# A change to a kernel

A Trainium2 kernel in raw Bass. Each change is traced through the code before it is run; then its result is given, and at the end why.

## The inputs

From the reference program:

~~~python
D_MODEL = 1024
BATCH = 1
SEQ = 512
DEPTH = 1
HEAD_DIM = 64
N_HEADS_NSA = 8
N_KV_NSA = 2
GROUP_NSA = N_HEADS_NSA // N_KV_NSA
N_HEADS_FOX = 8
MIX_WIDTH = (N_HEADS_NSA + N_HEADS_FOX) * HEAD_DIM
NSA_Q_W = N_HEADS_NSA * HEAD_DIM
NSA_KV_W = N_KV_NSA * HEAD_DIM
FOX_W = N_HEADS_FOX * HEAD_DIM
PROJ_SIZES = (NSA_Q_W, NSA_KV_W, NSA_KV_W, NSA_KV_W, NSA_KV_W, NSA_KV_W, NSA_KV_W,
              3 * N_HEADS_NSA, FOX_W, FOX_W, FOX_W, N_HEADS_FOX)
IN_WIDTH = sum(PROJ_SIZES)
D_FF = 2816
D_PLE = 256
ROPE_THETA = 500000.0
ROT_DIM = HEAD_DIM // 4
CMP_BLOCK = 32
CMP_STRIDE = 16
CMP_HIDDEN = 256
SEL_BLOCK = 64
SEL_TOPK = 16
WINDOW = 512
NSA_Q_BLOCK = 32
FOX_Q_BLOCK = 128
FORCED_SCORE = 1e6
EPS = 1e-6
NEG = -1e30
N_META = 16
HGRN_HEADS = 8
HGRN_EXPAND = 128
HGRN_FDIM = HGRN_HEADS * HGRN_EXPAND
HGRN_VDIM = D_MODEL
HGRN_HEAD_V = HGRN_VDIM // HGRN_HEADS
CONV_DIM = D_MODEL
CONV_WIDTH = 3
FFN_CONV_WIDTH = 3
CHUNK = 64
IN_TOTAL = sum(IN_SIZES)
def setup_inputs(seed=0):
    out = dict(first_inputs(seed))
    for name, value in second_inputs(seed + 1).items():
        if name != "x":
            out[name + "_2"] = value
    return out
def setup_inputs(seed=0):
    import zlib
    import numpy as np
    out = dict(_drawn_inputs(seed))
    spreads = {}
    factors = {'q_norm_nsa': 2.757,
     'k_norm_cmp': 3.819,
     'k_norm_slc': 5.796,
     'k_norm_win': 6.628,
     'cmp_pos_k': 8.0,
     'cmp_pos_v': 3.469,
     'ffn2_norm': 3.491,
     'ple_gate_norm': 6.872,
     'ple_norm': 2.844,
     'lb_param_2': 8.0,
     'attn_norm_w_2': 4.246,
     'hgrn_norm_w_2': 61.747,
     'ffn_norm_w_2': 26.692,
     'ffn_conv_b_2': 40.075,
     'final_norm_w_2': 7.79}
    for name, (base, spread) in spreads.items():
        noise = np.random.default_rng([zlib.crc32(name.encode()), seed]).standard_normal(out[name].shape)
        drawn = base * np.exp(spread * noise) if base else spread * noise
        out[name] = jnp.asarray(drawn.astype(out[name].dtype))
    for name, factor in factors.items():
        out[name] = (out[name] * factor).astype(out[name].dtype)
    return out
~~~

## The kernel

This version passes the check below. Parts that the changes do not touch are left out, as marked.

~~~python
from contextlib import ExitStack
import concourse.bass as bass
from concourse import mybir
F32 = mybir.dt.float32
F32R = mybir.dt.float32r
U8 = mybir.dt.uint8
ACT = mybir.ActivationFunctionType
ALU = mybir.AluOpType
AX_X = mybir.AxisListType.X
P = 128
D = 1024
KD = D // P
S = 512
M = 16
T = M + S
TT = S // P
# ... lines 17 to 19 left out
NH = 8
# ... lines 21 to 26 left out
UNIT = 2048
# ... lines 28 to 32 left out
QA, KC, GA_C, QF, FL_C = 0, 512, 1280, 1304, 2840
U_QA, U_KC, U_VC, U_KS, U_VS, U_KW, U_VW, U_QF, U_KF, U_VF = 0, 4, 5, 6, 7, 8, 9, 10, 14, 18
U_N = 22
# ... lines 36 to 38 left out
W_DN1 = W_UP1 + 22
W_IN1 = W_DN1 + 11
W_OUT1 = W_IN1 + 12
W_UP2 = W_OUT1 + 4
W_DN2 = W_UP2 + 22
W_PLG = W_DN2 + 11
W_PLP = W_PLG + 4
W_IN2 = W_PLP + 1
W_OUT2 = W_IN2 + 36
W_UP3 = W_OUT2 + 4
# ... lines 49 to 54 stand in the diff
     ("out_norm_nsa", 4), ("out_norm_fox", 4), ("attn_norm_w_2", 8), ("ffn_norm_w_2", 8),
     ("ffn_conv_b_2", 22), ("hgrn_norm_w_2", 1)],
# ... lines 57 to 60 left out
NROWS = [sum(n for _, n in r) for r in ROWS]
NROWS[2] += len(HEAD_ROWS)
def column(name, c=0):
    for t, rows in enumerate(ROWS):
        at = 0
# ... lines 66 to 68 left out
            at += k
        if t == 2:
# ... lines 71 to 77 stand in the diff
FOX_STEPS = [(hh, i, 0) for hh in range(4) for i in range(TT)]
STEPS = 2 * len(NSA_STEPS) + 2 * len(FOX_STEPS)
# ... lines 80 to 100 left out
LEVEL_SEQ = level_sequence()
# ... lines 102 to 107 left out
def build(nc, a, out):
    ctx = ExitStack()
    with ctx:
# ... lines 111 to 117 left out
        def at(name, shape, off, dt=F32):
            return nc.alloc_sbuf_tensor_at(name, shape, dt, offset=base + off)
        def sb(name, shape, dt=F32):
            n = 1 if dt == U8 else 4
            for x in shape[1:]:
                n *= x
            return at(name, shape, area(n), dt)
        h = sb("h", [P, KD, T])
        XN = area(2 * KD * T * 4)
        xh = at("xh", [P, KD, T], XN, F32R)
        xl = at("xl", [P, KD, T], XN + KD * T * 4, F32R)
        raw = sb("raw", [P, 2, UNIT])
        whi = sb("whi", [P, 2, UNIT], F32R)
        wlo = sb("wlo", [P, 2, UNIT], F32R)
        TMP = area(4 * T * 4)
        tmp = at("tmp", [P, 4, T], TMP)
        ident = sb("ident", [P, P])
        causal = sb("causal", [P, P])
        headones = sb("headones", [P, P])
        rot = sb("rot", [P, P])
# ... lines 138 to 140 left out
        cmpneg = sb("cmpneg", [P, TT, 32])
        cmprow = sb("cmprow", [P, TT])
        levelmask = sb("levelmask", [P, 8, P], U8)
        cols = sb("cols", [P, 3, P])
# ... lines 145 to 151 stand in the diff
        lbt = sb("lbt", [P, 4, 8])
        ttm = sb("ttm", [P, 2, VH, 8])
        AR = area(2 * FT * S * 4)
# ... lines 155 to 161 left out
        R2 = AR + U_N * S * 4
        w1 = at("w1", [P, 2, 16, CH], R2)
        blk = at("blk", [P, 2, 16, NKV, 32], R2 + 32768)
        vtok = at("vtok", [P, TT, 768], R2)
        otok = at("otok", [P, TT, D], R2 + 12288)
        prob = at("prob", [P, 3, S], R2 + 28672)
        probT = at("probT", [P, 3, TT, P], R2 + 34816)
        hid = at("hid", [P, 2, 2, NKV, 32], R2 + 40960)
        kcmp = at("kcmp", [P, 64], R2 + 41984)
# ... lines 171 to 177 stand in the diff
        qst = at("qst", [P, 2, S], XN + 8192)
        cst = at("cst", [8, 4, S], XN + 12288)
        cum = at("cum", [8, S], XN + 20480)
# ... lines 181 to 186 stand in the diff
        eT = at("eT", [P, KD, S], AR + 16384)
        p_tok = at("p_tok", [P, TT, DP], AR + 32768)
# ... lines 189 to 204 left out
        ps = ctx.enter_context(nc.psum_tensor("ps", [P, 8, 512], F32))
        def sem(name):
            return ctx.enter_context(nc.semaphore(name))
        const_in = sem("const_in"); ident_in = sem("ident_in"); levels_in = sem("levels_in"); rows_in = sem("rows_in"); x_in = sem("x_in")
        raw_in = [sem("raw_in0"), sem("raw_in1")]
        cmp_in = sem("cmp_in"); p_in = sem("p_in"); gain_in = sem("gain_in"); stored = sem("stored")
# ... lines 211 to 217 stand in the diff
        acth_done = sem("acth_done"); actl_done = sem("actl_done")
        conv_in = sem("conv_in"); conv_step = sem("conv_step")
        u_ready = sem("u_ready"); gatep_done = sem("gatep_done")
        usq = sem("usq"); ussq = sem("ussq"); ustd = sem("ustd"); urstd = sem("urstd")
        urb = sem("urb"); unorm = sem("unorm"); urot = sem("urot"); rope_step = sem("rope_step")
# ... lines 223 to 229 stand in the diff
        o_step = sem("o_step"); o_done = sem("o_done")
        osq_done = sem("osq_done"); ostd = sem("ostd"); orstd = sem("orstd"); oscaled = sem("oscaled")
        otr = sem("otr")
        pT_done = sem("pT_done"); pT_cp = sem("pT_cp"); ph_ready = sem("ph_ready"); pl_ready = sem("pl_ready")
        gate_ready = sem("gate_ready"); e_mm = sem("e_mm"); e_ready = sem("e_ready")
        sig_done = sem("sig_done"); p2_step = sem("p2_step"); p2_free = sem("p2_free")
        lev_cp = sem("lev_cp"); hsq = sem("hsq"); hssq = sem("hssq"); hstd = sem("hstd"); hrstd = sem("hrstd")
        hrb = sem("hrb"); h2_step = sem("h2_step")
        vev = sem("vev"); k_ready = sem("k_ready"); az = sem("az")
        lev_mm = sem("lev_mm"); lev_sel = sem("lev_sel"); lev_up = sem("lev_up")
        amx_mm = sem("amx_mm"); amx_cp = sem("amx_cp"); o2_mm = sem("o2_mm"); o2_cp = sem("o2_cp")
        fT = sem("fT"); fsq = sem("fsq"); fstd = sem("fstd"); frstd = sem("frstd"); f_ready = sem("f_ready")
# ... lines 242 to 247 left out
        WHOLE = [(M, S, 0)]
        BOTH = [(0, HB, 0), (HB, HB, 1)]
        CONV = [(M - 4, 258, 0), (M + 254, 258, 1)]
        SSQ, RB = 5, 6
# ... lines 252 to 256 left out
        def _(sp):
            def const(dst, src):
                sp.dma_start(dst, src).then_inc(const_in, 16)
# ... lines 260 to 263 left out
            sp.dma_start(levels_f[:], a["k_levels"]).then_inc(levels_in, 16)
            for t, rows in enumerate(ROWS):
                r = 0
                for name, n in rows:
                    src = a[name]
                    for _ in range(len(src.shape) - 1):
                        src = src.flatten_outer_dims() if len(src.shape) > 2 else src
                    if len(src.shape) == 2:
                        src = src.rearrange("a b -> (a b)")
                    sp.dma_start(rows_t[r:r + n, t, :], src.rearrange("(a b) -> a b", b=P)).then_inc(rows_in, 16)
                    r += n
            for name in HEAD_ROWS:
                for half in range(2):
                    sp.dma_start(rows_t[r:r + 1, 2, half * HD:(half + 1) * HD], a[name]).then_inc(rows_in, 16)
                r += 1
            const(causal[:], a["k_causal"])
            const(headones[:], a["k_headones"])
            const(rot[:], a["k_rot"])
            const(cosb[:], a["k_cos"])
# ... lines 283 to 289 stand in the diff
                sp.dma_start(w_view(raw, slot, kt), src).then_inc(raw_in[slot], 16)
            def col_unit(name):
# ... lines 292 to 309 left out
            def square(first, name):
                w = col_unit(name)
                s = first % 2
                with sp.Fori(0, 2) as i:
                    for e in range(2):
                        load(first + 2 * i + e, (s + e) % 2, KD, w((2 * i + e) * UC))
            up(W_UP1, "ffn1_wg", "ffn1_wu")
            down(W_DN1, "ffn1_wd")
            w = col_unit("w_in")
            s = W_IN1 % 2
            with sp.Fori(0, 2) as i:
                for e in range(2):
# ... lines 322 to 331 stand in the diff
            sp.wait_ge(h_ready, 2 * KD)
            for n, name in enumerate(("cmp_k_w1", "cmp_v_w1")):
                sp.dma_start(w1[:, n], a[name][0].rearrange("(k p) n -> p k n", p=P)).then_inc(cmp_in, 16)
            for n, name in enumerate(("cmp_k_w2", "cmp_v_w2")):
                sp.dma_start(w2[:, n], a[name][0].rearrange("(k p) n -> p k n", p=P)).then_inc(cmp_in, 16)
            square(W_OUT1, "w_out")
            up(W_UP2, "ffn2_wg", "ffn2_wu")
            down(W_DN2, "ffn2_wd")
            sp.wait_ge(h_ready, 4 * KD)
            sp.dma_start(p_tok[:], a["p"][0, 0].rearrange("(i p) n -> p i n", p=P)).then_inc(p_in, 16)
            square(W_PLG, "ple_w_gate")
            load(W_PLP, W_PLP % 2, 2, a["ple_w_proj"][0].rearrange("(k p) n -> p k n", p=P))
            w = col_unit("w_in_2")
            s = W_IN2 % 2
            for n, (c0, c1) in enumerate(((C_Q, C_F), (C_G, C_GA), (C_C, C_X), (C_B, C_GB))):
                with sp.Fori(0, 4) as i:
                    load(W_IN2 + 8 * n + 2 * i, s, KD, w(c0 + i * UC))
                    load(W_IN2 + 8 * n + 2 * i + 1, 1 - s, KD, w(c1 + i * UC))
            with sp.Fori(0, 2) as i:
                for e in range(2):
                    load(W_IN2 + 32 + 2 * i + e, (s + e) % 2, KD, w(C_V + (2 * i + e) * UC))
            square(W_OUT2, "w_out_2")
# ... lines 354 to 356 left out
            sp.wait_ge(h_ready, 7 * KD)
            sp.dma_start(gainb[:], a["final_norm_w_2"].rearrange("(a n) -> a n", a=1).to_broadcast([P, D])).then_inc(gain_in, 16)
            for i in range(TT):
                sp.wait_ge(f_ready, 2 * (i + 1))
                sp.dma_start(out[0, i * P:(i + 1) * P, :], y_tok[:, i, :]).then_inc(stored, 16)
            sp.wait_ge(stored, 16 * TT)
        @block.gpsimd
        def _(pool):
            nc.gpsimd.memset(ones1[:], 1.0).then_inc(setup, 1)
# ... lines 366 to 369 left out
            def lo(u, slot, n=UNIT):
                pool.wait_ge(hi_ready, u + 1)
                nc.gpsimd.tensor_tensor(wlo[:, slot, 0:n], raw[:, slot, 0:n], whi[:, slot, 0:n].bitcast(F32),
                                        ALU.subtract).then_inc(lo_ready, 1)
            def lo_run(u0, u1):
                s = u0 % 2
                with pool.Fori(0, (u1 - u0) // 2) as i:
                    for e in range(2):
                        lo(u0 + 2 * i + e, (s + e) % 2)
# ... lines 379 to 385 stand in the diff
            def hi(u, slot, landed, used=None, n=UNIT):
                act.wait_ge(raw_in[slot], landed)
                if used is not None:
                    act.wait_ge(tiles_done, used)
                nc.scalar.activation(whi[:, slot, 0:n], raw[:, slot, 0:n], ACT.Copy).then_inc(hi_ready, 1)
# ... lines 391 to 395 left out
            def hi_one(u, n=UNIT):
                if u < W_END:
                    hi(u, u % 2, raw_count(u), used_count(u - 2) if u >= 2 else None, n)
            def squares(m, ready, src, c0):
# ... lines 400 to 408 stand in the diff
            def norm(m, v, w, x_only):
                c0 = M if x_only else 0
                squares(m, lambda n: (h_ready, KD * w + n + 1), lambda n: h[:, n, c0:T], c0)
                for n in range(KD):
                    act.wait_ge(normed, KD * v + n + 1)
                    nc.scalar.activation(xh[:, n, c0:T], tmp[:, n % 4, c0:T], ACT.Copy).then_inc(xh_ready, 1)
            def ffn_up(g, first, conv=False):
                with act.Fori(0, F // UC) as i:
                    t0 = tile0(first) + 4 * i
                    hi_pair(first, i)
                    for j in range(2):
                        act.wait_ge(tiles_done, t0 + j + 1)
                        if conv:
                            nc.scalar.activation(tmp[:, j, M - 4:T].rearrange("p (a b) -> p a b", a=2),
                                                 ps[:, 2 * j:2 * j + 2, 0:258], ACT.Copy).then_inc(conv_in, 1)
                        else:
                            nc.scalar.activation(tmp[:, j, M:T], ps[:, j, :], ACT.Silu).then_inc(gate_done, 1)
# ... lines 426 to 433 left out
            def ffn_down(first):
                with act.Fori(0, 5) as i:
                    hi_pair(first, i)
                hi_one(first + 11)
            def square(first):
                with act.Fori(0, 2) as i:
                    hi_pair(first, i)
            act.wait_ge(setup, 4)
            for t in range(3):
                act.wait_ge(colsT, t + 1)
                nc.scalar.activation(cols[:, t, 0:NROWS[t]], ps[:, t, 0:NROWS[t]], ACT.Copy).then_inc(cols_ready, 1)
            hi_one(0)
            act.wait_ge(tiles_done, 1)
            nc.scalar.activation(h[:, :, 0:M], ps[:, 3, 0:KD * M].rearrange("p (n m) -> p n m", n=KD), ACT.Copy).then_inc(meta_ready, 1)
            for n in range(KD):
                act.wait_ge(xT, n + 1)
                nc.scalar.activation(h[:, n, M:T], ps[:, (n + 4) % 8, :], ACT.Copy).then_inc(h_ready, 1)
# ... lines 451 to 454 left out
            ffn_down(W_DN1)
            norm(1, 1, 1, True)
            t0 = tile0(W_IN1)
            with act.Fori(0, 2) as i:
                hi_pair(W_IN1, i)
# ... lines 460 to 472 stand in the diff
                    act.wait_ge(tiles_done, t0 + 12 + 4 * i + j + 1)
                    nc.scalar.activation(uT[:, bass.ds(U_QF + 4 * i + j, 1), :], ps[:, j:j + 1, :], ACT.Copy).then_inc(u_ready, 1)
            act.wait_ge(u_ready, U_N + 1)
            for n, t in enumerate(NORMED):
                if n >= 4:
                    act.wait_ge(ussq, n - 3)
                nc.scalar.activation(tmp[:, n % 4, 0:S], uT[:, t, :], ACT.Square).then_inc(usq, 1)
            act.wait_ge(ussq, len(NORMED))
            nc.scalar.activation(std[:, 0:112], ps[:, 7, 0:112], ACT.Sqrt, bias=epsc[:, 0:1], scale=1.0 / HD).then_inc(ustd, 1)
            for n, t in enumerate((U_VC, U_KC)):
                if t == U_KC:
                    act.wait_ge(rope_step, 3 * ROPED.index(t) + 3)
                for par in range(2):
                    for g in range(NKV):
# ... lines 487 to 494 stand in the diff
            nc.scalar.activation(flg[:, 0, :], flg[:, 1, :], ACT.Ln, bias=1.0).then_inc(fl_step, 1)
# ... lines 496 to 503 left out
            nc.scalar.activation(kcsq[:], ps[:, 6, 256:320], ACT.Square).then_inc(cmp_sq, 1)
            nc.scalar.activation(vcmp[:], ps[0:32, 6, 320:448].rearrange("p (g d) -> p g d", g=NKV), ACT.Copy).then_inc(cmp_sq, 1)
            act.wait_ge(cmp_mm, 4)
            nc.scalar.activation(kcr[:], ps[:, 6, 448:512], ACT.Sqrt, bias=epsc[:, 0:1], scale=1.0 / HD).then_inc(cmp_sq, 1)
            for n in range(6):
                act.wait_ge(vtr, n + 1)
                nc.scalar.activation(vtok[:, :, n * P:(n + 1) * P], ps[:, 2 + n % 2, :].rearrange("p (i d) -> p i d", i=TT),
                                     ACT.Copy).then_inc(v_ready, 1)
# ... lines 512 to 634 left out
            for n in range(VH):
                act.wait_ge(normed, 6 * KD + n + 1)
                nc.scalar.activation(xh[:, n, :], tmp[:, n % 4, :], ACT.Copy).then_inc(xh_ready, 1)
# ... lines 638 to 641 left out
            for i in range(TT):
                for e in range(2):
# ... lines 644 to 647 left out
                    nc.scalar.activation(tmp[:, 0, 0:S], ps[:, n, :], ACT.Square, accum_out=rstd[:, n:n + 1]).then_inc(fsq, 1)
            act.wait_ge(fsum, 1)
            nc.scalar.activation(std[:, 0:TT], std[:, 8:8 + TT], ACT.Sqrt, bias=epsc[:, 0:1], scale=1.0 / D).then_inc(fstd, 1)
        @block.vector
        def _(dve):
            def split_lo(v, n, c0):
# ... lines 654 to 659 stand in the diff
            def norm(m, v, gain, x_only):
                c0 = M if x_only else 0
                rsqrt(m, 1 if x_only else 0)
                dve.wait_ge(rb_done, m + 1)
                for n in range(KD):
                    if n >= 4:
                        dve.wait_ge(xl_ready, KD * v + n - 3)
                    if x_only:
                        nc.vector.scalar_tensor_tensor(tmp[:, n % 4, M:T], h[:, n, M:T], col(gain, n), ps[:, RB, :],
                                                       ALU.mult, ALU.mult).then_inc(normed, 1)
                    else:
                        nc.vector.scalar_tensor_tensor(halves(tmp[:, n % 4, :]), halves(h[:, n, :]), col(gain, n),
                                                       ps[:, RB:RB + 2, 0:HB], ALU.mult, ALU.mult).then_inc(normed, 1)
# ... lines 673 to 675 left out
            def ffn_up(g, first, conv=False):
                with dve.Fori(0, F // UC) as i:
                    t0 = tile0(first) + 4 * i
                    if conv:
                        for j in range(2):
# ... lines 681 to 686 left out
                            nc.vector.tensor_scalar(y, at_[:, M:T], wc(2), bc, ALU.mult, ALU.add).then_inc(conv_step, 1)
                            dve.wait_ge(conv_step, s0 + 1)
                            nc.vector.scalar_tensor_tensor(y, at_[:, M - 1:T - 1], wc(1), y, ALU.mult, ALU.add).then_inc(conv_step, 1)
                            dve.wait_ge(conv_step, s0 + 2)
                            nc.vector.scalar_tensor_tensor(y, at_[:, M - 2:T - 2], wc(0), y, ALU.mult, ALU.add).then_inc(conv_step, 1)
                    for j in range(2):
                        dve.wait_ge(gate_done, FT * g + 2 * i + j + 1)
                        dve.wait_ge(tiles_done, t0 + 2 + j + 1)
                        nc.vector.tensor_tensor(tmp[:, 2 + j, 0:S], tmp[:, j, M:T], ps[:, 4 + 2 * j if conv else 2 + j, :],
                                                ALU.mult).then_inc(prod_done, 1)
                        dve.wait_ge(acth_done, FT * g + 2 * i + j + 1)
# ... lines 698 to 708 stand in the diff
            t, r = column("lb_param_2")
            l0, l1 = cols[:, t, r:r + 8], cols[:, t, r + 8:r + 16]
# ... lines 711 to 715 left out
            nc.vector.tensor_tensor(lbt[:, 2, :], lbt[:, 0, :], lbt[:, 1, :], ALU.add).then_inc(lb_step, 1)
            dve.wait_ge(lb_step, 3)
            nc.vector.reciprocal(lbt[:, 3, :], lbt[:, 2, :]).then_inc(lb_step, 1)
            dve.wait_ge(lb_step, 4)
# ... lines 720 to 728 stand in the diff
            dve.wait_ge(q_scaled, 2)
            for n, t in enumerate(NORMED):
# ... lines 731 to 735 left out
            for n, t in enumerate(ROPED):
                if t in NORMED:
                    dve.wait_ge(unorm, NORMED.index(t) + 1)
                nc.vector.tensor_tensor(tmp[:, n % 2, 0:S], uT[:, t, :], cosb[:], ALU.mult).then_inc(rope_step, 1)
                dve.wait_ge(urot, n + 1)
                nc.vector.tensor_tensor(tmp[:, 2 + n % 2, 0:S], ps[:, 4 + n % 2, :], sinb[:], ALU.mult).then_inc(rope_step, 1)
# ... lines 742 to 749 stand in the diff
                kind = 1 - n
                dve.wait_ge(blk_cp, 4 * (n + 1))
                t, r = column("cmp_pos_v" if kind else "cmp_pos_k")
                pos = cols[:, t, r:r + 16].unsqueeze(2).to_broadcast([P, 16, NC])
                for g in range(NKV):
                    nc.vector.tensor_tensor(blk[:, kind, :, g, 0:NC], blk[:, kind, :, g, 0:NC], pos, ALU.add).then_inc(blk_ready, 1)
            dve.wait_ge(fl_step, 2)
            nc.vector.scalar_tensor_tensor(flg[:, 1, :], flg[:, 2, :], 0.0, flg[:, 0, :], ALU.min, ALU.subtract).then_inc(fl_v, 1)
            dve.wait_ge(fl_v, 3)
            nc.vector.tensor_tensor_scan(cum[:], ones1[0:8, 0:1].to_broadcast([8, S]), flg[:, 1, :], 0.0,
                                         ALU.mult, ALU.add).then_inc(fl_v, 1)
            dve.wait_ge(cmp_sq, 3)
            nc.vector.reciprocal(kcr[:], kcr[:]).then_inc(cmp_step, 1)
            dve.wait_ge(cmp_step, 1)
# ... lines 764 to 770 stand in the diff
            def attention(n0, steps, fox):
                NS = len(steps)
                with dve.Fori(0, 2) as it:
                    s0 = n0 + NS * it
                    t0 = 3 * n0 + 3 * NS * it
                    if fox:
                        for hh in range(4):
                            nc.vector.tensor_scalar(cst[:, hh, :], cum[:], ident[0:8, bass.ds(4 * it + hh, 1)], None,
                                                    ALU.mult).then_inc(c_staged, 1)
                    for s in range(NS + 2):
# ... lines 781 to 786 left out
                        if s >= 2:
# ... lines 788 to 803 left out
                            else:
                                dve.wait_ge(o_done, s0 + q)
                                nc.vector.scalar_tensor_tensor(o, ps[:, 6 + q % 2, 0:HD], rg, o, ALU.mult, ALU.add).then_inc(o_done, 1)
# ... lines 807 to 809 left out
            nc.vector.reciprocal(rstd[:, 0:8], std[:, 0:8]).then_inc(orstd, 1)
            dve.wait_ge(orstd, 1)
            for n in range(2 * TT):
                o = otok[:, n // 2, n % 2 * S:(n % 2 + 1) * S]
# ... lines 814 to 838 stand in the diff
            def tile_of(buf, i, j):
                return buf[:, bass.ds(2 * i + j, 1), :].rearrange("p a (b c) -> p (a b) c", b=2)
            t2 = [halves(tmp[:, j, :]) for j in range(4)]
            for n in range(4):
                s1 = 4 * (2, 1, 1, 1)[n]
                with dve.Fori(0, 4) as i:
                    t0 = tile0(W_IN2) + 16 * n + 4 * i
                    f0 = P2 + 16 * n + 4 * i
                    if n == 0:
# ... lines 848 to 850 left out
                        for j in range(2):
                            dve.wait_ge(sig_done, 4 * i + j + 3)
                            nc.vector.tensor_scalar(Fg[:, bass.ds(2 * i + j, 1), :], tmp[:, 2 + j:3 + j, :], lb[:, 1, bass.ds(2 * i + j, 1)],
                                                    lb[:, 0, bass.ds(2 * i + j, 1)], ALU.mult, ALU.add).then_inc(p2_free, 1)
# ... lines 855 to 899 left out
            for lv in range(-1, LEVELS):
                while idx < len(LEVEL_SEQ) and LEVEL_SEQ[idx][0] == lv:
                    _, n, bank = LEVEL_SEQ[idx]
# ... lines 903 to 921 left out
                else:
                    src = Tod if lv % 2 else Tev
# ... lines 924 to 943 left out
            nc.vector.reciprocal(rstd[:, 0:40], std[:, 0:40]).then_inc(hrstd, 1)
            for n in range(KD):
# ... lines 946 to 948 left out
                dve.wait_ge(hrb, n + 1)
# ... lines 950 to 953 left out
                nc.vector.tensor_tensor(tmp[:, n % 4, :], tmp[:, n % 4, :], GA[:, n, :], ALU.mult).then_inc(h2_step, 1)
                dve.wait_ge(h2_step, 2 * n + 2)
                nc.vector.tensor_tensor(tmp[:, n % 4, :], tmp[:, n % 4, :], YB[:, n, :], ALU.add).then_inc(normed, 1)
# ... lines 957 to 965 stand in the diff
            dve.wait_ge(fsq, 2 * TT)
            sums = rstd[:, 0:2 * TT].rearrange("p (i e) -> p i e", e=2)
            nc.vector.tensor_tensor(std[:, 8:8 + TT], sums[:, :, 0], sums[:, :, 1], ALU.add).then_inc(fsum, 1)
            dve.wait_ge(fstd, 1)
            nc.vector.reciprocal(rstd[:, 8:8 + TT], std[:, 0:TT]).then_inc(frstd, 1)
# ... lines 971 to 977 left out
        def _(pe):
            mm = nc.tensor.matmul
# ... lines 980 to 989 left out
            X = (xh, xl)
            def pair(u, p, free, ready=None, banks=1, splits=(WHOLE, WHOLE)):
                for half in range(2):
                    pe.wait_ge(lo_ready, u + half + 1)
                    for e in range(2):
                        j = 2 * half + e
# ... lines 996 to 1017 stand in the diff
                    return last
                mm(ps[:, bank, 0:M], colof(0)[0:M].to_broadcast([M, P]), ident[0:M, 0:M], start=True, stop=True)
                for i in range(TT):
                    c = M + i * P
                    while c < M + (i + 1) * P:
                        b = c // HB
                        end = min(M + (i + 1) * P, (b + 1) * HB)
                        at_ = c - M - i * P
                        last = mm(ps[:, bank + b, c - b * HB:end - b * HB], colof(1 + i).to_broadcast([P, P]),
                                  ident[:, at_:at_ + end - c], start=True, stop=True)
                        c = end
                return last
# ... lines 1030 to 1043 left out
            def ffn_down(g, first):
                s = first % 2
                def unit(u, slot, k, start=False, stop=False):
                    pe.wait_ge(lo_ready, u + 1)
                    pe.wait_ge(actl_done, FT * g + k + 2)
                    wh, wl = w_view(whi, slot, 2), w_view(wlo, slot, 2)
                    for n in range(KD):
                        for e in range(2):
                            for q, (w, x) in enumerate(((wh, act_h), (wl, act_h), (wh, act_l))):
                                last = mm(ps[:, (n + 5) % 8, :], w[:, e, n * P:(n + 1) * P],
                                          x[:, bass.ds(k + e, 1), :].rearrange("p a s -> p (a s)"),
                                          start=(start and e == 0 and q == 0), stop=(stop and e == 1 and q == 2))
                        if stop:
                            last.then_inc(tiles_done, 1)
                    if not stop:
                        last.then_inc(tiles_done, 2)
                pe.wait_ge(prod_done, FT * (g + 1))
                unit(first, s, 0, start=True)
                with pe.Fori(0, 4) as i:
                    for e in range(2):
                        unit(first + 1 + 2 * i + e, (s + 1 + e) % 2, 4 * i + 2 + 2 * e)
                unit(first + 9, (s + 9) % 2, 18)
                unit(first + 10, s, 20, stop=True)
            def square(first, v, ready, w, banks=1, splits=(WHOLE, WHOLE)):
                for i in range(2):
                    pair(first + 2 * i, first % 2,
                         (lambda j: pe.wait_ge(ready, w + j + 1)) if i else None, v if i == 0 else None, banks, splits)
            pe.wait_ge(ident_in, 16)
            pe.wait_ge(rows_in, 16 * N_ROWS)
            for t in range(3):
                nc.tensor.transpose(ps[:, t, 0:NROWS[t]], rows_t[0:NROWS[t], t, :], ident[0:NROWS[t], 0:NROWS[t]]).then_inc(colsT, 1)
# ... lines 1075 to 1078 left out
            for n in range(KD):
# ... lines 1080 to 1083 left out
                    pe.wait_ge(meta_ready, 1)
                for i in range(TT):
# ... lines 1086 to 1095 stand in the diff
            pe.wait_ge(lo_ready, W_IN1 + 5)
            for e in range(2):
                pe.wait_ge(u_ready, 4 + e + 1)
# ... lines 1099 to 1111 stand in the diff
                pair(W_IN1 + 6 + 2 * i, s, lambda j: pe.wait_ge(u_ready, 8 + 4 * i + j))
            pe.wait_ge(const_in, 16 * N_CONST)
            two = headones[:, 0:P:HD]
            for n in range(len(NORMED)):
                pe.wait_ge(usq, n + 1)
                for i in range(TT):
                    last = mm(ps[:, 7, 28 * i + 2 * n:28 * i + 2 * n + 2], tmp[:, n % 4, i * P:(i + 1) * P], two, start=True, stop=True)
# ... lines 1119 to 1126 stand in the diff
                    pe.wait_ge(unorm, NORMED.index(t) + 1)
                if n >= 2:
                    pe.wait_ge(rope_step, 3 * n - 4)
                mm(ps[:, 4 + n % 2, :], rot[:], uT[:, t, :], start=True, stop=True).then_inc(urot, 1)
# ... lines 1131 to 1230 left out
            for n in range(KD):
                if n >= 4:
                    pe.wait_ge(normed, 2 * KD + n - 3)
                for i in range(TT):
# ... lines 1235 to 1244 stand in the diff
                for i in range(TT):
                    last = nc.tensor.transpose(ps[:, 4 + e, i * P:(i + 1) * P], p_tok[:, i, e * P:(e + 1) * P], ident[:])
# ... lines 1247 to 1250 left out
            wh, wl = w_view(whi, W_PLP % 2, 2), w_view(wlo, W_PLP % 2, 2)
            for n in range(KD):
                for k in range(2):
                    for q, (w, x) in enumerate(((wh, p_h), (wl, p_h), (wh, p_l))):
# ... lines 1255 to 1262 stand in the diff
                def step(i, ready):
                    pair(W_IN2 + 8 * n + 2 * i, s, lambda j: pe.wait_ge(p2_free, P2 + 16 * n + 4 * i - 4 + need[j]), ready, 2, (BOTH, BOTH))
# ... lines 1265 to 1271 left out
            for u in range(4):
# ... lines 1273 to 1277 left out
                for g in range(TT + 1):
                    c0 = 0 if g == 0 else M + (g - 1) * P
# ... lines 1280 to 1312 left out
            for n in range(VH):
# ... lines 1314 to 1330 left out
                mm(ps[:, 4, n * M:(n + 1) * M], V[0:M, 0, f], Am[:, n, :], start=True, stop=True).then_inc(o2_mm, 1)
            for n in range(VH):
                pe.wait_ge(hsq, n + 1)
                for i in range(TT + 1):
                    c0 = 0 if i == 0 else M + (i - 1) * P
                    last = mm(ps[:, 5, n * 5 + i:n * 5 + i + 1], tmp[:, n % 4, c0:c0 + P], ones1[:], start=True, stop=True)
                last.then_inc(hssq, 1)
            pe.wait_ge(hrstd, 1)
# ... lines 1339 to 1348 stand in the diff
                for e in range(2):
                    n = 2 * i + e
                    pe.wait_ge(h_ready, 7 * KD)
                    for c in range(4):
                        last = nc.tensor.transpose(ps[:, n, c * P:(c + 1) * P], h[:, 4 * e + c, M + i * P:M + (i + 1) * P], ident[:])
                    last.then_inc(fT, 1)
_IN = ["x", "p", "ffn1_norm", "ffn1_wg", "ffn1_wu", "ffn1_wd", "mix_norm", "w_in", "b_forget", "q_norm_nsa",
# ... lines 1356 to 1406 left out
~~~

## The check

Each version is built for the chip and then run in the instruction-level simulator with its race detector on. The run must end, and the outputs must be finite and agree with the reference within bounds. A version can fail by a data race, a semaphore race, a deadlock, NaN or inf, wrong values, a read of memory that it has not written, or a refusal by the build. The simulator fills memory that was never written with NaN and refuses most reads of bytes that still belong to an earlier tile. The race detector takes semaphore waits and drains, with what follows from them, as order. Queue order serves between TensorE's matmuls and transposes, except in the row-tile case below; on another engine it does not order a compute instruction's write after an earlier compute instruction's read, whatever the distance. It also counts as data races, when nothing orders them, two engines on one PSUM bank and 32-partition quadrant, reads included; two matmuls from different row tiles of one tiling mode into one bank and quadrant; and two Pool instructions in which different Q7 cores both read or both write the same 16 partitions, the cores being counted from each operand's start partition. A wait on an engine's compute instruction covers its earlier compute instructions. Most reads of SBUF or PSUM bytes last written under another tensor's name are refused, padding included.

## Change 1, to the kernel above

~~~diff
--- before.py
+++ after.py
@@ -49,6 +49,7 @@
 W_DN3 = W_UP3 + 22
 W_END = W_DN3 + 11
 GATE_UNIT = W_IN1 + 5
+FL0 = 32
 C_Q, C_F, C_V, C_G, C_B, C_C, C_X, C_GA, C_GB = [D * n for n in range(9)]
 ROWS = [
     [("ffn1_norm", 8), ("mix_norm", 8), ("ffn2_norm", 8), ("ple_gate_norm", 8), ("ple_norm", 8),
@@ -71,7 +72,7 @@
             return t, at + HEAD_ROWS.index(name)
     raise KeyError(name)
 def raw_count(u):
-    return 16 * (u // 2 + 1) + (16 if u >= GATE_UNIT and u % 2 == GATE_UNIT % 2 else 0)
+    return 16 * (u // 2 + 1) + (32 if u >= GATE_UNIT and u % 2 == GATE_UNIT % 2 else 0)
 def used_count(u):
     return 1 + 2 * (u + 1) + 6 * sum(u >= w for w in (W_DN1 + 10, W_DN2 + 10, W_PLP, W_DN3 + 10))
 NSA_STEPS = [(hh, i, b) for hh in range(4) for i in range(TT) for b in (0, 1, 2)]
@@ -145,7 +146,7 @@
         ones1 = sb("ones1", [P, 1])
         epsc = sb("epsc", [P, 1])
         negones = sb("negones", [8, P])
-        forget_b = sb("forget_b", [8, 1])
+        forget_b = sb("forget_b", [FL0 + NH, 1])
         std = sb("std", [P, 112])
         rstd = sb("rstd", [P, 112])
         lb = sb("lb", [P, 2, 8])
@@ -171,7 +172,7 @@
         kcsq = at("kcsq", [P, 64], R2 + 42240)
         kcr = at("kcr", [P, 64], R2 + 42496)
         vcmp = at("vcmp", [32, NKV, HD], R2 + 42752)
-        gsig = at("gsig", [P, TT, 32], R2 + 43264)
+        gsig = at("gsig", [P, TT, 24], R2 + 43264)
         w2 = at("w2", [P, 2, 2, HD], R2 + 43776)
         stat = at("stat", [P, 4, 4], R2 + 44800)
         kD = at("kD", [P, 2, NKV, S], XN)
@@ -181,6 +182,7 @@
         flg = at("flg", [8, 3, S], XN + 22528)
         kst = at("kst", [P, 2, S], XN + 22528)
         osq = at("osq", [P, S], XN + 28672)
+        gateT1 = at("gateT1", [FL0 + NH, S], R2 + 28672)
         kcst = at("kcst", [P, 32], XN + 30720)
         vcst = at("vcst", [32, HD], XN + 30848)
         gateT = at("gateT", [P, KD, S], AR)
@@ -211,7 +213,7 @@
         hi_ready = sem("hi_ready"); lo_ready = sem("lo_ready"); tiles_done = sem("tiles_done")
         setup = sem("setup"); colsT = sem("colsT"); cols_ready = sem("cols_ready")
         xT = sem("xT"); meta_ready = sem("meta_ready"); hid_zero = sem("hid_zero"); gc_ready = sem("gc_ready"); e_step = sem("e_step"); fsum = sem("fsum"); lb_step = sem("lb_step"); lb_exp = sem("lb_exp"); q_scaled = sem("q_scaled")
-        h_ready = sem("h_ready"); sq_ready = sem("sq_ready"); ssq_done = sem("ssq_done")
+        h_ready = sem("h_ready"); sq_ready = sem("sq_ready"); sq_added = sem("sq_added"); ssq_done = sem("ssq_done")
         std_ready = sem("std_ready"); rstd_ready = sem("rstd_ready"); rb_done = sem("rb_done")
         normed = sem("normed"); xh_ready = sem("xh_ready"); xl_ready = sem("xl_ready")
         gate_done = sem("gate_done"); prod_done = sem("prod_done")
@@ -223,7 +225,7 @@
         kdup = sem("kdup"); vtr = sem("vtr"); v_ready = sem("v_ready")
         blk_cp = sem("blk_cp"); blk_ready = sem("blk_ready"); hid_mm = sem("hid_mm")
         hid_ready = sem("hid_ready"); cmp_mm = sem("cmp_mm"); cmp_sq = sem("cmp_sq"); cmp_step = sem("cmp_step")
-        g_ready = sem("g_ready"); fl_mm = sem("fl_mm"); fl_step = sem("fl_step"); fl_v = sem("fl_v")
+        g_ready = sem("g_ready"); gate_mm = sem("gate_mm"); fl_step = sem("fl_step"); fl_v = sem("fl_v")
         q_staged = sem("q_staged"); c_staged = sem("c_staged")
         score_done = sem("score_done"); nmax_done = sem("nmax_done"); exp_done = sem("exp_done")
         trans_done = sem("trans_done"); ptev_done = sem("ptev_done"); pv_done = sem("pv_done")
@@ -283,7 +285,7 @@
             const(sinb[:], a["k_sin"])
             const(cmpneg[:], a["k_cmpneg"])
             const(cmprow[:], a["k_cmprow"])
-            const(forget_b[:], a["b_forget"].rearrange("a n -> n a"))
+            const(forget_b[FL0:FL0 + NH, :], a["b_forget"].rearrange("a n -> n a"))
             def load(u, slot, kt, src, free=True):
                 if free:
                     sp.wait_ge(lo_ready, u - 1)
@@ -322,10 +324,10 @@
                     load(W_IN1 + 2 * i + e, (s + e) % 2, KD, w((2 * i + e) * UC))
             load(W_IN1 + 4, s, KD, w(4 * UC))
             gate_w = a["w_in"][0].rearrange("(k p) n -> p k n", p=P)
-            gslot = raw[:, 1 - s, 0:KD * 32].rearrange("p (k n) -> p k n", k=KD)
+            gslot = raw[:, 1 - s, 0:KD * P].rearrange("p (k n) -> p k n", k=KD)
             sp.wait_ge(lo_ready, GATE_UNIT - 1)
-            sp.dma_start(gslot[:, :, 0:24], gate_w[:, :, GA_C:GA_C + 24]).then_inc(raw_in[1 - s], 16)
-            sp.dma_start(gslot[:, :, 24:32], gate_w[:, :, FL_C:FL_C + 8]).then_inc(raw_in[1 - s], 16)
+            for c0, c1, col0 in ((0, FL0, GA_C), (FL0, FL0 + NH, FL_C), (FL0 + NH, P, 0)):
+                sp.dma_start(gslot[:, :, c0:c1], gate_w[:, :, col0:col0 + c1 - c0]).then_inc(raw_in[1 - s], 16)
             with sp.Fori(0, 3) as i:
                 for e in range(2):
                     load(W_IN1 + 6 + 2 * i + e, (s + e) % 2, KD, w(QF + (2 * i + e) * UC))
@@ -379,7 +381,7 @@
                 if (u1 - u0) % 2:
                     lo(u1 - 1, (u1 - 1) % 2)
             lo_run(0, GATE_UNIT)
-            lo(GATE_UNIT, GATE_UNIT % 2, KD * 32)
+            lo(GATE_UNIT, GATE_UNIT % 2, KD * P)
             lo_run(GATE_UNIT + 1, W_END)
         @block.scalar
         def _(act):
@@ -400,9 +402,9 @@
                 for n in range(KD):
                     act.wait_ge(*ready(n))
                     if n >= 4:
-                        act.wait_ge(ssq_done, KD * m + n - 3)
-                    nc.scalar.activation(tmp[:, n % 4, c0:T], src(n), ACT.Square).then_inc(sq_ready, 1)
-                act.wait_ge(ssq_done, KD * (m + 1))
+                        act.wait_ge(sq_added, (KD - 1) * m + n - 3)
+                    nc.scalar.activation(tmp[:, n % 3 if n else 3, c0:T], src(n), ACT.Square).then_inc(sq_ready, 1)
+                act.wait_ge(ssq_done, m + 1)
                 first = 1 if c0 else 0
                 nc.scalar.activation(std[:, first:5], ps[:, SSQ, first:5], ACT.Sqrt, bias=epsc[:, 0:1],
                                      scale=1.0 / D).then_inc(std_ready, 1)
@@ -460,13 +462,13 @@
                 for j in range(4):
                     act.wait_ge(tiles_done, t0 + 4 * i + j + 1)
                     nc.scalar.activation(uT[:, bass.ds(4 * i + j, 1), :], ps[:, j:j + 1, :], ACT.Copy).then_inc(u_ready, 1)
-            hi_one(GATE_UNIT, KD * 32)
+            hi_one(GATE_UNIT, KD * P)
             hi_one(GATE_UNIT + 1)
             for j in range(2):
                 act.wait_ge(tiles_done, t0 + 8 + j + 1)
                 nc.scalar.activation(uT[:, 8 + j, :], ps[:, j, :], ACT.Copy).then_inc(u_ready, 1)
             act.wait_ge(tiles_done, used_count(GATE_UNIT))
-            nc.scalar.activation(gsig[:, :, :].rearrange("p i n -> p (i n)"), ps[:, 2, 0:TT * 32], ACT.Copy).then_inc(u_ready, 1)
+            nc.scalar.activation(gateT1[:], ps[0:FL0 + NH, 2, :], ACT.Copy).then_inc(u_ready, 1)
             with act.Fori(0, 3) as i:
                 hi_pair(W_IN1, i, 6)
                 for j in range(4):
@@ -487,8 +489,8 @@
                         s0 = uT[g * HD:(g + 1) * HD, t, par:par + 1]
                         win = bass.AP(tensor=s0.tensor, offset=s0.offset, ap=[s0.ap[0], [2, CB // 2], [CS, NC]])
                         nc.scalar.activation(blk[par * HD:(par + 1) * HD, 1 - n, :, g, 0:NC], win, ACT.Copy).then_inc(blk_cp, 1)
-            act.wait_ge(fl_mm, 2)
-            nc.scalar.activation(gsig[:, :, 0:24], gsig[:, :, 0:24], ACT.Sigmoid).then_inc(g_ready, 1)
+            act.wait_ge(gate_mm, 1)
+            nc.scalar.activation(gsig[:], ps[:, 7, 0:TT * 24].rearrange("p (i n) -> p i n", i=TT), ACT.Sigmoid).then_inc(g_ready, 1)
             act.wait_ge(fl_v, 2)
             nc.scalar.activation(flg[:, 1, :], flg[:, 0, :], ACT.Exp).then_inc(fl_step, 1)
             act.wait_ge(fl_step, 1)
@@ -654,6 +656,18 @@
                 dve.wait_ge(xh_ready, KD * v + n + 1)
                 nc.vector.tensor_tensor(xl[:, n, c0:T], tmp[:, n % 4, c0:T], xh[:, n, c0:T].bitcast(F32),
                                         ALU.subtract).then_inc(xl_ready, 1)
+            def add_square(m, n, c0):
+                dve.wait_ge(sq_ready, KD * m + n + 1)
+                if n > 1:
+                    dve.wait_ge(sq_added, (KD - 1) * m + n - 1)
+                nc.vector.tensor_tensor(tmp[:, 3, c0:T], tmp[:, 3, c0:T], tmp[:, n % 3, c0:T], ALU.add).then_inc(sq_added, 1)
+            def updates(m, x_only, update):
+                c0 = M if x_only else 0
+                for n in range(KD):
+                    update(n)
+                    if n > 1:
+                        add_square(m, n - 1, c0)
+                add_square(m, KD - 1, c0)
             def rsqrt(m, first):
                 dve.wait_ge(std_ready, m + 1)
                 nc.vector.reciprocal(rstd[:, first:5], std[:, first:5]).then_inc(rstd_ready, 1)
@@ -698,11 +712,16 @@
                         nc.vector.tensor_tensor(act_l[:, bass.ds(2 * i + j, 1), :], tmp[:, 2 + j:3 + j, 0:S],
                                                 act_h[:, bass.ds(2 * i + j, 1), :].bitcast(F32),
                                                 ALU.subtract).then_inc(actl_done, 1)
-            def ffn_down(first, scale):
-                for n in range(KD):
+            def ffn_down(first, scale, m=None):
+                def add(n):
                     dve.wait_ge(tiles_done, used_count(first + 9) + n + 1)
                     nc.vector.scalar_tensor_tensor(h[:, n, M:T], ps[:, (n + 5) % 8, :], scale, h[:, n, M:T],
                                                    ALU.mult, ALU.add).then_inc(h_ready, 1)
+                if m is None:
+                    for n in range(KD):
+                        add(n)
+                else:
+                    updates(m, True, add)
             dve.wait_ge(cols_ready, 3)
             for n in ("q_norm_nsa", "q_norm_fox"):
                 nc.vector.tensor_scalar(col(n), col(n), HD ** -0.5, None, ALU.mult).then_inc(q_scaled, 1)
@@ -720,9 +739,10 @@
             nc.vector.tensor_tensor(lb[:, 0, :], lbt[:, 0, :], lbt[:, 3, :], ALU.mult).then_inc(lb_step, 1)
             dve.wait_ge(lb_step, 5)
             nc.vector.tensor_scalar(lb[:, 1, :], lb[:, 0, :], -1.0, 1.0, ALU.mult, ALU.add).then_inc(p2_free, P2)
+            updates(0, True, lambda n: None)
             norm(0, 0, "ffn1_norm", True)
             ffn_up(0, W_UP1)
-            ffn_down(W_DN1, 0.5)
+            ffn_down(W_DN1, 0.5, 1)
             norm(1, 1, "mix_norm", True)
             dve.wait_ge(ustd, 1)
             nc.vector.reciprocal(rstd[:, 0:112], std[:, 0:112]).then_inc(urstd, 1)
@@ -742,8 +762,8 @@
                 dve.wait_ge(rope_step, 3 * n + 2)
                 nc.vector.tensor_tensor(uT[:, t, :], tmp[:, n % 2, 0:S], tmp[:, 2 + n % 2, 0:S], ALU.add).then_inc(rope_step, 1)
             nc.vector.memset(hid[:], 0.0).then_inc(hid_zero, 1)
-            dve.wait_ge(fl_mm, 2)
-            nc.vector.tensor_scalar(flg[:, 2, :], ps[0:8, 7, :], forget_b[:, 0:1], None, ALU.add).then_inc(fl_v, 1)
+            dve.wait_ge(u_ready, 11)
+            nc.vector.tensor_scalar(flg[:, 2, :], gateT1[FL0:FL0 + NH, :], forget_b[FL0:FL0 + NH, 0:1], None, ALU.add).then_inc(fl_v, 1)
             dve.wait_ge(fl_v, 1)
             nc.vector.scalar_tensor_tensor(flg[:, 0, :], flg[:, 2, :], -1.0, flg[:, 2, :], ALU.mult, ALU.min).then_inc(fl_v, 1)
             for n in range(2):
@@ -764,7 +784,7 @@
             nc.vector.scalar_tensor_tensor(kcmp[:], ps[:, 6, 256:320], col("k_norm_cmp"), kcr[:], ALU.mult, ALU.mult).then_inc(cmp_step, 1)
             dve.wait_ge(g_ready, 1)
             for i in range(TT):
-                gc = gsig[:, i, 0:24].rearrange("p (n c) -> p n c", c=3)[:, :, 0]
+                gc = gsig[:, i, :].rearrange("p (n c) -> p n c", c=3)[:, :, 0]
                 nc.vector.tensor_scalar(gc, gc, cmprow[:, i:i + 1], None, ALU.mult).then_inc(gc_ready, 1)
             dve.wait_ge(gc_ready, TT)
             dve.wait_ge(fl_v, 4)
@@ -814,25 +834,28 @@
                 nc.vector.tensor_scalar(o, o, rstd[:, n:n + 1], None, ALU.mult).then_inc(oscaled, 1)
             for n in range(KD):
                 split_lo(2, n, M)
-            for n in range(KD):
+            def add_attention(n):
                 dve.wait_ge(tiles_done, tile0(W_OUT1) + n + 1)
                 nc.vector.tensor_tensor(h[:, n, M:T], h[:, n, M:T], ps[:, n % 4, :], ALU.add).then_inc(h_ready, 1)
+            updates(2, True, add_attention)
             norm(2, 3, "ffn2_norm", True)
             ffn_up(1, W_UP2)
-            ffn_down(W_DN2, 0.5)
+            ffn_down(W_DN2, 0.5, 3)
             norm(3, 4, "ple_gate_norm", True)
             for e in range(2):
                 dve.wait_ge(ph_ready, e + 1)
                 nc.vector.tensor_tensor(p_l[:, e, :], ps[:, 4 + e, :], p_h[:, e, :].bitcast(F32), ALU.subtract).then_inc(pl_ready, 1)
+            updates(4, True, lambda n: None)
             rsqrt(4, 1)
             dve.wait_ge(rb_done, 5)
-            for n in range(KD):
+            def add_embedding(n):
                 t = eT[:, n, :]
                 nc.vector.scalar_tensor_tensor(t, t, col("ple_norm", n), ps[:, RB, :], ALU.mult, ALU.mult).then_inc(e_step, 1)
                 dve.wait_ge(e_step, 2 * n + 1)
                 nc.vector.tensor_tensor(t, t, gateT[:, n, :], ALU.mult).then_inc(e_step, 1)
                 dve.wait_ge(e_step, 2 * n + 2)
                 nc.vector.tensor_tensor(h[:, n, M:T], h[:, n, M:T], t, ALU.add).then_inc(h_ready, 1)
+            updates(5, False, add_embedding)
             norm(5, 5, "attn_norm_w_2", False)
             def bank2(j):
                 return ps[:, 2 * j:2 * j + 2, 0:HB]
@@ -957,9 +980,10 @@
                 if n:
                     split_lo(6, n - 1, 0)
             split_lo(6, KD - 1, 0)
-            for n in range(KD):
+            def add_mixed(n):
                 dve.wait_ge(tiles_done, tile0(W_OUT2) + n + 1)
                 nc.vector.tensor_tensor(halves(h[:, n, :]), halves(h[:, n, :]), bank2(n % 4), ALU.add).then_inc(h_ready, 1)
+            updates(6, False, add_mixed)
             norm(6, 7, "ffn_norm_w_2", False)
             ffn_up(2, W_UP3, conv=True)
             ffn_down(W_DN3, 1.0)
@@ -996,22 +1020,16 @@
                         if free is not None:
                             free(j)
                         tile_mm(j, e, (p + half) % 2, X, splits[half], banks, ready if j == 0 else None)
-            def norm_stats(m, w, x_only):
+            def norm_stats(m, x_only):
                 c0s = [0] * (not x_only) + [M + i * P for i in range(TT)]
                 f = 1 if x_only else 0
-                for n in range(KD):
-                    pe.wait_ge(sq_ready, KD * m + n + 1)
-                    if n == 0 and w is not None:
-                        pe.wait_ge(h_ready, KD * w + (7 if w == 5 else 1))
-                    for i, c0 in enumerate(c0s):
-                        last = mm(ps[:, SSQ, f + i:f + i + 1], tmp[:, n % 4, c0:c0 + P], ones1[:],
-                                  start=(n == 0 and i == 0), stop=(n == KD - 1), skip_group_check=True)
-                    last.then_inc(ssq_done, 1)
+                pe.wait_ge(sq_added, (KD - 1) * (m + 1))
+                for i, c0 in enumerate(c0s):
+                    last = mm(ps[:, SSQ, f + i:f + i + 1], tmp[:, 3, c0:c0 + P], ones1[:], start=True, stop=True)
+                last.then_inc(ssq_done, 1)
                 pe.wait_ge(rstd_ready, m + 1)
-                if w is not None:
-                    pe.wait_ge(h_ready, KD * w + KD)
-                spread(rstd, lambda i: rstd[:, i:i + 1], x_only, RB).then_inc(rb_done, 1)
-            def spread(_, colof, x_only, bank):
+                spread(lambda i: rstd[:, i:i + 1], x_only, RB).then_inc(rb_done, 1)
+            def spread(colof, x_only, bank):
                 if x_only:
                     for i in range(TT):
                         last = mm(ps[:, bank, i * P:(i + 1) * P], colof(1 + i).to_broadcast([P, P]), ident[:], start=True, stop=True)
@@ -1086,10 +1104,10 @@
                     last = nc.tensor.transpose(ps[:, b, i * P:(i + 1) * P], x_tok[:, i, n * P:(n + 1) * P], ident[:])
                 last.then_inc(xT, 1)
             pe.wait_ge(setup, 3)
-            norm_stats(0, 0, True)
+            norm_stats(0, True)
             ffn_up(0, 0, W_UP1)
             ffn_down(0, W_DN1)
-            norm_stats(1, 1, True)
+            norm_stats(1, True)
             s = W_IN1 % 2
             pair(W_IN1, s, None, 1)
             pair(W_IN1 + 2, s, lambda j: pe.wait_ge(u_ready, j + 1))
@@ -1099,13 +1117,10 @@
                 tile_mm(e, e, s, X, WHOLE, 1)
             pe.wait_ge(lo_ready, GATE_UNIT + 1)
             pe.wait_ge(u_ready, 7)
-            gh, gl = [w[:, 1 - s, 0:KD * 32].rearrange("p (k n) -> p k n", k=KD) for w in (whi, wlo)]
-            for i in range(TT):
-                c = slice(M + i * P, M + (i + 1) * P)
-                for k in range(KD):
-                    for q, (w, x) in enumerate(((gh, xh), (gl, xh), (gh, xl))):
-                        last = mm(ps[:, 2, i * 32:(i + 1) * 32], x[:, k, c], w[:, k, :],
-                                  start=(k == 0 and q == 0), stop=(k == KD - 1 and q == 2))
+            gh, gl = [w[:, 1 - s, 0:KD * P].rearrange("p (k n) -> p k n", k=KD) for w in (whi, wlo)]
+            for k in range(KD):
+                for q, (w, x) in enumerate(((gh, xh), (gl, xh), (gh, xl))):
+                    last = mm(ps[:, 2, :], w[:, k, :], x[:, k, M:T], start=(k == 0 and q == 0), stop=(k == KD - 1 and q == 2))
             last.then_inc(tiles_done, 2)
             pe.wait_ge(u_ready, 11)
             with pe.Fori(0, 3) as i:
@@ -1119,8 +1134,8 @@
                 last.then_inc(ussq, 1)
             pe.wait_ge(urstd, 1)
             for i in range(TT):
-                last = nc.tensor.transpose(ps[0:8, 7, i * P:(i + 1) * P], gsig[:, i, 24:32], ident[:])
-            last.then_inc(fl_mm, 2)
+                last = nc.tensor.transpose(ps[:, 7, i * 24:(i + 1) * 24], gateT1[0:24, i * P:(i + 1) * P], ident[0:24, 0:24])
+            last.then_inc(gate_mm, 1)
             def turned(n):
                 t = ROPED[n]
                 if t in NORMED:
@@ -1235,10 +1250,10 @@
                     last = nc.tensor.transpose(ps[:, 4 + n % 4, i * P:(i + 1) * P], otok[:, i, n * P:(n + 1) * P], ident[:])
                 last.then_inc(otr, 1)
             square(W_OUT1, 2, h_ready, 2 * KD)
-            norm_stats(2, 2, True)
+            norm_stats(2, True)
             ffn_up(1, 3, W_UP2)
             ffn_down(1, W_DN2)
-            norm_stats(3, 3, True)
+            norm_stats(3, True)
             square(W_PLG, 4, gate_ready, 0)
             pe.wait_ge(p_in, 16)
             for e in range(2):
@@ -1255,8 +1270,8 @@
                         last = mm(ps[:, (n + 6) % 8, :], w[:, k, n * P:(n + 1) * P], x[:, k, :], start=(k == 0 and q == 0), stop=(k == 1 and q == 2))
                 last.then_inc(tiles_done, 1)
             pe.wait_ge(e_ready, KD)
-            norm_stats(4, None, True)
-            norm_stats(5, 4, False)
+            norm_stats(4, True)
+            norm_stats(5, False)
             s = W_IN2 % 2
             for n in range(4):
                 need = (2, 4, 2, 4) if n == 2 else (1, 2, 3, 4)
@@ -1339,10 +1354,10 @@
             for n in range(VH):
                 if n >= 2:
                     pe.wait_ge(h2_step, 2 * (n - 2) + 1)
-                spread(None, lambda i: rstd[:, n * 5 + i:n * 5 + i + 1], False, 6 if n % 2 == 0 else 2).then_inc(hrb, 1)
+                spread(lambda i: rstd[:, n * 5 + i:n * 5 + i + 1], False, 6 if n % 2 == 0 else 2).then_inc(hrb, 1)
             pe.wait_ge(h2_step, 2 * VH)
             square(W_OUT2, 6, h_ready, 5 * KD, 2, (BOTH, BOTH))
-            norm_stats(6, 5, False)
+            norm_stats(6, False)
             ffn_up(2, 7, W_UP3, conv=True)
             ffn_down(2, W_DN3)
             for i in range(TT):
~~~

### Trace

1. The diff, in order.
- `FL0 = 32`; `raw_count` adds 32 instead of 16 from `GATE_UNIT`.
- `forget_b` becomes [40, 1], loaded at rows 32:40; `gsig` shrinks to [P, 4, 24].
- New `gateT1` [40, 512] at `R2 + 28672`.
- New semaphore `sq_added`; `fl_mm` becomes `gate_mm`.
- Gate unit: `gslot` 8×128, three DMAs; `lo` and `hi_one` over 1024 columns.
- ACT `squares`: new slots of `tmp`, waits on `sq_added` and `ssq_done >= m + 1`.
- ACT copies bank 2 to `gateT1`; Sigmoid reads bank 7.
- DVE: `add_square`, `updates` for m = 0..6; `flg[:, 2]` read from `gateT1`.
- PE `norm_stats`: one matmul per column from `tmp[:, 3]`, `h_ready` waits removed; gate matmul transposed into bank 2; transposes into bank 7.

2. Gate DMAs. Ranges are 0:32, 32:40, 40:128, three increments of 16. An ordinary unit counts 16, so the excess is 32, matching `raw_count`. Source columns 1280:1312, 2840:2848, 0:88; the width is 2848, so the second ends at the edge. All 1024 columns that `hi` and `lo` read are written. Columns 24:32 and 40:128 give rows nobody uses.

3. Gate matmul. `w[:, k, :]` is 128×128 and `x[:, k, M:T]` has 512 columns, one bank. `u_ready >= 7` is the copy of bank 2 in trip i = 1 (4 + 2 + 1). The `gateT1` copy is increment 8 + 2 + 1 = 11; PE's `u_ready >= 11` precedes reuse of the bank, and DVE's new wait names the same value.

4. Where does `gateT1` lie? Bytes R2+28672 to R2+30720, inside `w1` (2×16×256×4 = 32768 bytes from R2, the offset at which `blk` begins). SP loads `w1` after `sp.wait_ge(h_ready, 2 * KD)`, standing after the `W_IN1` loads: `sp.dma_start(w1[:, n], ...)`. Offset 28672 falls in `w1[:, 1]` (16384 to 32768), at k = 12 and 13.

5. Order of the two writes. The last load before the `w1` DMA is u = W_IN1+11, waiting `lo_ready >= W_IN1 + 10`, that is `lo(W_IN1+9)`, after `hi(W_IN1+9)`. In ACT's stream `hi_one(GATE_UNIT + 1)` does W_IN1+6, then comes the `gateT1` copy, then the loop with `hi_pair(W_IN1, i, 6)`. The body of `hi_pair` is left out; since W_IN1+6 is already done, W_IN1+9 falls in the loop, after the copy. A wait on a compute instruction covers the engine's earlier compute instructions, so the copy is ordered before the DMA. The two writes do not race; `w1` lands on top of `gateT1`.

6. Who reads `gateT1`, and when? PE: `transpose(..., gateT1[0:24, ...], ident[0:24, 0:24])` after `pe.wait_ge(urstd, 1)`. DVE: `tensor_scalar(flg[:, 2, :], gateT1[32:40, :], ...)` after the rope loop. Both follow all projections. SP's DMA waits on nothing from these readers: its conditions are `h_ready >= 16` and the `lo_ready` chain, met while PE still runs the last pairs. Conversely, neither reader waits on `cmp_in` in the printed lines between the projection loop and the transposes: those waits are `const_in`, `usq`, `urstd`. So the DMA write and the PE read touch the same bytes, partitions 0:24.

7. Which comes first in time? The DMA is issued once `lo(W_IN1+9)` is done and the W_IN1+11 load is issued. After that PE still has pair i = 2 (four tiles of 24 matmuls), the copies, 14 squares, the Sqrt and the reciprocal. The two 2 MiB transfers therefore land before the transposes in all likelihood. The DMA write itself is ordered after the ACT copy, so against that copy it raises nothing. At either reader the bytes were last written under the name `w1`, and are read as `gateT1`: the check refuses most such reads.

8. A second consequence: partitions 0:40 of those bytes cannot hold both tensors, so the gates would be compression weights, and values would be wrong even without a report.

9. Squares, m = 0. ACT slots for n = 0..7: 3, 1, 2, 0, 1, 2, 0, 1. `add_square(0, n)` adds slot n % 3 into slot 3, giving `sq_added` = n for n = 1..7. Square 4 overwrites slot 1 after `sq_added >= 1`, the add that read it; square 5 waits 2 for slot 2; square 6 waits 3 for slot 0; square 7 waits 4 for slot 1. Each add waits `sq_ready >= n + 1` and, for n > 1, the previous add. For m = 6 the last add gives 49, and PE waits 7×7 = 49.

10. Deadlock in `updates`? Add n−1 follows `update(n)` and needs square n−1, which needs `h_ready` from `update(n−1)` and `sq_added >= n − 4`, all earlier in DVE's stream. With m = 4 the squares depend on the embedding copies, whose lines are left out; PE's embedding matmuls need `pl_ready`, issued before `updates(4, ...)`. No cycle appears.

11. Removed `h_ready` waits. PE writes banks 5, 6, 7 in `norm_stats`. `ffn_down` reads bank (n+5) % 8 in `add(n)`; all eight precede the last add, which PE awaits through `sq_added`. For m = 6 the reads of `bank2(n % 4)` precede it likewise. Closed by `pe.wait_ge(sq_added, (KD - 1) * (m + 1))`.

12. Each column matmul has `start=True, stop=True` in bank 5. The Trainium skill, PSUM — Partial Sum Buffer, states that the flag clears bits and leaves data, and nothing accumulates here. ACT reads after `ssq_done >= m + 1`. DVE's later write of `tmp[:, 3]` follows `rb_done`, a later PE instruction.

13. For m = 5, `c0 = 0`: squares cover 0:T and the adds do too; the first matmul reads columns 0:128 of slot 3, all written. Square 0 overwrites slot 3 after ACT's own wait on `ssq_done >= 5`.

14. Bank 7. The transposes follow `urstd`, which follows ACT's Sqrt read of the bank through `ustd`. Input [24, 128] gives output [128, 24], 96 columns. The Sigmoid waits `gate_mm >= 1`. In the DVE instruction the input and pointer scalar both start at partition 32, the output at 0; `forget_b` rows 32:40 are the ones loaded.

15. Weighing. The normalisation rewrite closes on its counts. The fault is the placement of `gateT1` inside `w1` while both are live. The ACT write is ordered before the DMA, the DMA is expected to complete well before the first reader, and `gateT1` is then read from bytes last written as `w1`. A race report on that same pair is the close second, wrong values third. The forecast is a refused read of another tensor's data.

Verdict before the run: it reads memory that it has not written, or goes out of bounds (chance of passing: 3 in 100).

### Result

The version read memory that it had not written, or went out of bounds.

~~~text
RuntimeError: Attempt to read data for sbuf tensor gateT1_103 (id: 61) accessed memory that's potentially conflicting with
  - w1_82 (line 120, 
~~~

## Trying a fix

Steps 4 to 7 found this fault. The refused read of `gateT1_103` names `w1_82` as the conflicting tensor, before the message is cut. Its place at `R2 + 28672` lies inside `w1`. The repair must supply 2048 bytes that stay untouched until both PE and DVE have read them. The first half of `blk` can, with one wait before its first write.

~~~diff
--- before.py
+++ after.py
@@ -183,5 +183,5 @@
         kst = at("kst", [P, 2, S], XN + 22528)
         osq = at("osq", [P, S], XN + 28672)
-        gateT1 = at("gateT1", [FL0 + NH, S], R2 + 28672)
+        gateT1 = at("gateT1", [FL0 + NH, S], R2 + 32768)
         kcst = at("kcst", [P, 32], XN + 30720)
         vcst = at("vcst", [32, HD], XN + 30848)
@@ -485,4 +485,5 @@
                 if t == U_KC:
                     act.wait_ge(rope_step, 3 * ROPED.index(t) + 3)
+                    act.wait_ge(fl_v, 1)
                 for par in range(2):
                     for g in range(NKV):
~~~

`w1` ends where `gateT1` now begins. The `U_VC` copies fill `blk[:, 1]`, from `R2 + 36864`; the `U_KC` copies overwrite `gateT1` only after `fl_v` 1, DVE's read, and after `rope_step`, which follows PE's transposes through `urot`. DVE reaches `fl_v` 1 before it waits on `blk_cp`, so no cycle shows in the printed lines. The risks are a left-out tensor live there and a left-out user of bank 7 unordered with the Sigmoid. Passing is likelier than not. Chance of passing: 76 in 100.

The patched version deadlocked.

~~~text
DeadlockException: Deadlock detected!
simulate(): machine quiescent with 40 timeline(s) still parked — deadlock:
  core 0 I-1891: parked on SemWait { wait: SyncWait { sync_type: semaphore, id: 105, ant_name: Some("raw_in0"), wait_mode: sem_ge_imm, wait_value: Some(704), wait_reg: None }, receive_overhead_ns: 4 }
  core 0 I-371: parked on SemWait { wait: SyncWait { sync_type: semaphore, id: 126, ant_name: Some("h_ready"), wait_mode: sem_ge_imm, wait_value: Some(32), wait_reg: None }, receive_overhead_ns: 0 }
  core 0 I-4613: parked on SemWait { wait: SyncWait { sync_type: semaphore, id: 127, ant_name: Some("sq_ready"), wait_mode: sem_ge_imm, wait_value: Some(26), wait_reg: None }, receive_overhead_ns: 7 }
  core 0 I-4615: parked on DeviceAcquire { device: Engine { engine: DVE, component: WAIT_STAGE }, role: OTHER, parts: DeviceParts { mask: 65535, mode: 0 } }
[cut]
~~~

### A second try, on top of the first

The first fault is gone; a deadlock that it hid now shows, before the cut. `raw_in0` >= 704 is ACT: it fits 16·42 + 32, unit 82, which is `W_PLG` if, as is likely, `W_UP1` is 0. That is `hi_one(first + 11)` in `ffn_down(W_DN2)`, ahead of the squares of m = 3. SP waits `h_ready` >= 32 for `p_tok` before it loads `W_PLG`. DVE waits `sq_ready` >= 26, `add_square(3, 1)`, with `h_ready` at 27. So ACT waits for SP, SP for DVE and DVE for ACT. The line at fault is `updates(m, True, add)`, which step 10 passed without SP. A repair can let the `W_PLG` load precede that wait. Moving the `p_tok` wait and DMA behind `square(W_PLG, ...)` keeps the interleaving. The other printed SP waits on `h_ready` stand behind the loads that their squares need.

~~~diff
--- before.py
+++ after.py
@@ -340,7 +340,7 @@
             up(W_UP2, "ffn2_wg", "ffn2_wu")
             down(W_DN2, "ffn2_wd")
+            square(W_PLG, "ple_w_gate")
             sp.wait_ge(h_ready, 4 * KD)
             sp.dma_start(p_tok[:], a["p"][0, 0].rearrange("(i p) n -> p i n", p=P)).then_inc(p_in, 16)
-            square(W_PLG, "ple_w_gate")
             load(W_PLP, W_PLP % 2, 2, a["ple_w_proj"][0].rearrange("(k p) n -> p k n", p=P))
             w = col_unit("w_in_2")
~~~

The first `W_PLG` load now waits only on `lo_ready`, so ACT leaves `ffn_down`, squares, and DVE reaches `h_ready` 32. `p_tok` keeps its wait behind the last use of `act_h`, and PE asks for `p_in` only after `square(W_PLG, ...)`, whose four units are loaded before that DMA. The `W_PLP` load follows once 32 is reached. What remains is a fault later in the kernel, in the embedding squares or the left-out lines, that neither run reached. Passing is likely. Chance of passing: 80 in 100.

The patched version passed the check.

The passing run confirms both patches together. The first patch alone removed the refused read and ended in the deadlock; the patched version was not run on a chip. They cure both faults and keep the interleaved squares. Given up: the `U_KC` copies into `blk` may no longer start before DVE's `flg` read, and the `p_tok` load no longer goes ahead of the `W_PLG` loads. Taking unit 82 for `W_PLG` rested on the left-out value of `W_UP1`.

## Why change 1 failed

Two rules decide the case. By the check's rule, most reads of bytes last written under another tensor's name are refused. The passing kernel had no `gateT1`; its gates sat in `gsig` at `R2 + 43264`, outside `w1`.

The second rule is that an in-order queue must not hold a load behind a wait whose count needs, through other queues, that same load. Before the change DVE's `ffn_down` did all its adds to `h` without waiting for a square, so SP's wait before `p_tok` was always met. The change put waits on ACT's squares between those adds, while ACT stood at the later load.

A chip could be harmed by the overlap (not run): if the DMA lands before the readers, the gates are computed from `cmp_v_w1` weights. The cycle of waits needs no overlap, so a chip that got that far would hang in it.

The trace in hindsight. The forecast was right for the change as run. Step 4 decided it by placing `gateT1` inside `w1[:, 1]`; steps 6 and 7 put the DMA before the readers. Step 7's claim of "nothing" raised at the DMA rested on step 5, which depends on the left-out body of `hi_pair`. Step 4 inferred `CH` = 256 from the offset of `blk`. The result settles step 15's doubt: a refused read, not a race report.

Step 10 missed the second fault. Its "No cycle appears" is false: it followed DVE's stream, but neither ACT's `hi_one(first + 11)`, which stands before the squares of m = 3, nor SP's wait for `h_ready` ahead of the load that this call needs. Likewise step 15's "closes on its counts" holds for the counts but not for progress. The patched version keeps the normalisation rewrite, whose counts steps 9 and 11 to 13 checked.

To carry over. When a change adds a tensor at a hand-chosen offset, work out its byte range against every tensor in that area, and check that each write under another name, early DMA loads included, either comes before the new tensor's own write or waits for its last reader, and that the new tensor's write waits for the last reader of what lay there. When it makes one engine wait for another, follow every queue that feeds that other engine, the DMA queue included, for a wait on something that the first engine does only after its new wait.
